# A change to a kernel

A Trainium2 kernel in raw Bass. Each change is traced through the code before it is run; then its result is given, and at the end why.

## The inputs

From the reference program:

~~~python
D_MODEL = 1024
BATCH = 1
SEQ = 512
DEPTH = 1
PLE_DIM = 256
N_HEADS = 8
HEAD_DIM = 64
N_KV_HEADS = 2
HEADS_PER_GROUP = N_HEADS // N_KV_HEADS
L_CMP = 32
D_STRIDE = 16
CMP_HIDDEN = 256
L_SLC = 64
N_SEL = 16
WINDOW = 512
Q_BLOCK = 128
N_BUCKETS = 32
MAX_EXACT = N_BUCKETS // 2
MAX_DISTANCE = 128
D_CONV = D_MODEL // 2
CONV_WIDTH = 31
D_FF = 2816
FFN_CONV_WIDTH = 3
EPS = 1e-6
NEG = -1e30
FORCE = 1e4
N_CONV_IN = 2 * D_CONV
N_Q = N_HEADS * HEAD_DIM
N_KV = 6 * N_KV_HEADS * HEAD_DIM
N_NSA_GATE = 3 * N_HEADS
N_MERGE = 2 * D_MODEL
N_IN = N_CONV_IN + N_Q + N_KV + N_NSA_GATE + N_MERGE
_first_inputs = first_inputs
_narrow_inputs = first_inputs
DEPTH_2 = 2
N_MIXERS = 2
N_HYENA = (DEPTH_2 + 1) // 2
N_RWKV = DEPTH_2 // 2
RMS_EPS = 1e-6
HY_ORDER = 2
HY_N_PROJ = HY_ORDER + 1
HY_SHORT_CONV = 3
HY_EMB = 33
HY_BANDS = (HY_EMB - 1) // 2
HY_FILTER_WIDTH = 64
HY_DECAY_TARGET = 1e-2
HY_FAST_DECAY_PCT = 0.3
HY_SLOW_DECAY_PCT = 1.5
RW_HEAD = 64
RW_DECAY_LORA = 64
def setup_inputs(seed=0):
    out = dict(first_inputs(seed))
    for name, value in second_inputs(seed + 1).items():
        if name != "x":
            out[name + "_2"] = value
    for name, value in third_inputs(seed + 2).items():
        if name != "x":
            out[name + "_3"] = value
    return out
def setup_inputs(seed=0):
    import zlib
    import numpy as np
    out = dict(_drawn_inputs(seed))
    spreads = {}
    factors = {}
    for name, (base, spread) in spreads.items():
        noise = np.random.default_rng([zlib.crc32(name.encode()), seed]).standard_normal(out[name].shape)
        drawn = base * np.exp(spread * noise) if base else spread * noise
        out[name] = jnp.asarray(drawn.astype(out[name].dtype))
    for name, factor in factors.items():
        out[name] = (out[name] * factor).astype(out[name].dtype)
    return out
~~~

## The kernel

This version passes the check below. Parts that the changes do not touch are left out, as marked.

~~~python
from contextlib import ExitStack
import numpy as np
import concourse.bass as bass
from concourse import mybir
ALU = mybir.AluOpType
ACT = mybir.ActivationFunctionType
F32 = mybir.dt.float32
F32R = mybir.dt.float32r
U32 = mybir.dt.uint32
AX = mybir.AxisListType.X
P = 128
SEQ = 512
D = 1024
KT = D // P
JT = SEQ // P
# ... lines 16 to 25 left out
        self.eng, self.sem, self.base, self.n = eng, sem, 0, 0
# ... lines 27 to 50 left out
        self.nc, self.aps, self.layout, self.ctx = nc, aps, layout, ctx
        self.weights = aps["weights"]
        self.total = self.weights.shape[0]
        self.first = 0
        self.cleared = []
        sb = self.sb
        self.ring = sb("weight_ring", [P, SLOTS, CHUNK])
# ... lines 58 to 66 left out
        at = self.layout["columns"][name][0]
        return self.cols[:, bass.ds(i + at, n)] if not isinstance(i, int) else self.cols[:, at + i:at + i + n]
    def con(self, name):
        at, n = self.layout["constants"][name]
# ... lines 71 to 77 left out
    def feed(self, sp, count, used, per=1, base=0):
# ... lines 79 to 91 left out
def stage(G, name, ctx, *semaphores):
    S = {s: G.nc.alloc_semaphore(f"{name}_{s}") for s in semaphores}
    def retire():
        for sem in G.cleared:
            G.nc.release_semaphore(sem)
        G.cleared = list(S.values())
        for sem in G.cleared:
            G.nc.gpsimd.sem_clear(sem)
    ctx.callback(retire)
    return S
# ... lines 102 to 122 left out
def project(pe, G, p, m, bank, rhs, k_tiles=KT, first_wait=None):
# ... lines 124 to 139 left out
def feed_forward(G, name, gain, taps, act_func, shift=0, keep=1.0):
# ... lines 141 to 145 left out
    with ExitStack() as ctx:
        S = stage(G, name, ctx, *RMS, "h_high", "h_split", "rounded", "split", "gate_val", "gate_free", "value_free", "centre", "tap",
                  "activated", "hidden", "tile_high", "tile_split", "down_used", "down_done", "added")
# ... lines 149 to 155 left out
        of = G.x if gain is None else G.hT
# ... lines 157 to 168 left out
        def _(pool):
            def low(p, i, h, up):
# ... lines 171 to 213 left out
        def _(act):
            def high(p, i, h, up):
# ... lines 216 to 315 left out
        at = 0
# ... lines 317 to 356 left out
TAPS = 31
# ... lines 358 to 400 left out
def front(G, T):
# ... lines 402 to 408 left out
    with ExitStack() as ctx:
        S = stage(G, "front", ctx, *RMS, "x_0", "x_1", "x_2", "x_3", "constants", "columns", "onehot", "looked_up", "rows_done", "stored",
                  "h_high", "h_split", "rounded", "split_by_pool", "split_by_dve", "split_ahead", "tile_done", "gate_done", "glu_done", "evacuated", "padded", "tap_done",
                  "gates_sum", "gates_done", "w2_copied", "hidden_sum", "hidden_bias", "hidden_done", "kv_sum", "kv_done",
                  "mg_sum", "mg_done", "conv_sum", "conv_mean", "centred", "conv_squared", "squares_sum", "var_done", "conv_root",
                  "conv_rstd", "scaled", "silu_done", "out_done", "mixed")
# ... lines 415 to 478 left out
        def _(pe):
# ... lines 480 to 489 left out
            def unit(n, bank, ready=None):
# ... lines 491 to 585 left out
        def _(act):
# ... lines 587 to 590 left out
            def high(n):
# ... lines 592 to 601 left out
            for n in range(18):
# ... lines 603 to 615 left out
                elif 12 <= n < 16:
                    m = n - 12
                    for odd in range(2):
                        of_rows = slice(64 * odd, 64 * odd + 64)
                        of = bass.AP(tensor=G.banks[of_rows, 4 + m, odd:odd + 1].tensor, offset=G.banks[of_rows, 4 + m, odd:odd + 1].offset,
# ... lines 621 to 676 left out
        def _(dve):
# ... lines 678 to 688 left out
            done = Link(dve, S["tap_done"])
# ... lines 690 to 692 left out
            def convolve(first, last):
                for n in range(first, last):
                    both, tap, t = n // (2 * TAPS), n % (2 * TAPS) // 2, n // (2 * TAPS) * 2 + n % 2
                    of, w = T.apad[:, t, tap:tap + SEQ], G.col("conv_w", t * TAPS + tap)
# ... lines 697 to 747 left out
def attention(G, T):
# ... lines 749 to 756 left out
    with ExitStack() as ctx:
        S = stage(G, "attn", ctx, "staged", "scored", "lowest", "expd", "turned", "copied", "weighed",
                  "inverted", "coefficient", "combined", "rounded", "split", "mg_sum", "mg_done")
# ... lines 760 to 833 left out
        def _(act):
            def high(f):
# ... lines 836 to 909 left out
        S = stage(G, "mix", ctx, "turned", "copied", "opened", "attn_done", "gated", "mixed", "mixed_high", "mixed_split",
                  "rounded", "split", "out_done", "added")
# ... lines 912 to 984 left out
def layer_embedding(G):
    nc = G.nc
    with ExitStack() as ctx:
        S = stage(G, "ple", ctx, *RMS, "p_loaded", "gate_sum", "gate_done", "embedded", "gated", "added")
# ... lines 989 to 993 left out
        def _(sp):
            sp.dma_start(pT[:, :, :], G.aps["pT"].rearrange("(k p) n -> p k n", p=P)).then_inc(S["p_loaded"], 16)
# ... lines 996 to 1032 left out
        S = stage(G, name, ctx, *RMS)
# ... lines 1034 to 1046 left out
def first_block(G):
    with ExitStack() as ctx:
        T = Shared()
        T.spread = G.nc.alloc_semaphore("bias_spread")
        T.W = G.sb("bias_tiles", [P, HEADS, BIAS_W], ctx=ctx)
        T.qT = G.sb("qT", [P, PER_GROUP, SEQ], ctx=ctx)
        T.kcol = G.sb("compress_columns", [P, 2, L_CMP // 2, GROUPS, N_CMP + 1], ctx=ctx)
        T.ksw = G.sb("keys_T", [P, 2, SEQ], ctx=ctx)
        T.vtok = G.sb("values", [P, JT, 256], ctx=ctx)
        T.gates = G.sb("branch_gates", [P, JT, 3 * HEADS], ctx=ctx)
        T.kcT = G.sb("compressed_keys_T", [P, N_CMP], ctx=ctx)
        T.vc = G.sb("compressed_values", [P, GROUPS * DH], ctx=ctx)
        T.h_parts = [G.sb("first_in_" + part, [P, KT, SEQ], F32R, ctx=ctx) for part in ("high", "low")]
        T.w_parts = [G.sb("first_weights_" + part, [P, 2, UNIT], F32R, ctx=ctx) for part in ("high", "low")]
# ... lines 1061 to 1064 left out
        T.o = G.sb("attn_out", [P, JT, SEQ], ctx=ctx)
        T.mgB = G.sb("merge_gates", [P, KT, SEQ], ctx=ctx)
# ... lines 1067 to 1105 left out
def lay_second(L, a):
    tile = lambda at, t: at + t * P + np.arange(P)
    wide = lambda v: np.concatenate([v, np.zeros((P - v.shape[0], v.shape[1]), np.float32)]) if v.shape[0] < P else v
# ... lines 1109 to 1141 left out
def hyena_filters(G, T):
    nc = G.nc
    with ExitStack() as ctx:
        S = stage(G, "filt", ctx, "decay_loaded", "layer_sum", "step", "sine_in", "sine_done", "filter_sum", "scaled", "added",
                  "spectra", "even_copied", "joined")
# ... lines 1147 to 1158 left out
        def _(sp):
            sp.dma_start(decay[:, :, :], G.aps["decay"].rearrange("(j p) n -> p j n", p=P)).then_inc(S["decay_loaded"], 16)
# ... lines 1161 to 1248 left out
def hyena_projection(G, T):
    nc = G.nc
    U_CHUNKS, X_CHUNKS = 4, 2
    with ExitStack() as ctx:
        S = stage(G, "hyin", ctx, *RMS, "edges", "tile_sum", "biased", "centre", "left", "right", "product", "h_high", "h_split", "rounded", "split")
# ... lines 1254 to 1288 left out
        def _(act):
            act.sem_inc(S["biased"], 8)
            def high(n):
# ... lines 1292 to 1310 left out
        def _(dve):
# ... lines 1312 to 1328 left out
            def u_chunk(p, i):
                for m in range(4):
                    n = 8 * i + 4 * p + m
                    convolve(p, i, m, n, c[:, m, :])
                    if m % 2:
                        dve.wait_ge(S["right"], 8 + n + 1)
                        dve.tensor_tensor(T.uT[:, 4 * i + 2 * p + m // 2, :], c[:, m - 1, :], c[:, m, :], ALU.mult)\
                           .then_inc(S["product"], 1)
                        dve.wait_ge(S["product"], 4 * i + 2 * p + m // 2 + 1)
# ... lines 1338 to 1342 left out
def hyena_convolution(G, T):
    nc = G.nc
    with ExitStack() as ctx:
        S = stage(G, "long", ctx, "turned", "copied", "spectra", "even_copied", "step", "joined", "product",
                  "back", "skipped", "gated", "out_done", "added")
# ... lines 1348 to 1362 left out
        def _(pe):
            for t in range(KT):
                of = parity(T.uT[:, t, :])
# ... lines 1366 to 1376 left out
            for m in range(KT):
                if m % 4 == 0:
                    pe.wait_ge(S["joined"], 8 if m else 6)
                    pe.wait_ge(S["product"], 8 if m else 4)
# ... lines 1381 to 1404 left out
        def _(dve):
            step = Link(dve, S["step"])
            def multiply(n):
# ... lines 1408 to 1421 left out
                for side, op in enumerate((ALU.add, ALU.subtract)):
                    step.mark(dve.tensor_tensor(k[:, 0, side, :], rr[:, 0, :], rr[:, 1, :], op))
                    ins = dve.tensor_tensor(k[:, 1, side, :], ri[:, 0, :], ri[:, 1, :], op)
                    ins.then_inc(S["product"], 1)
# ... lines 1426 to 1445 left out
        T = Shared()
        T.spectrum = G.sb("filter_spectrum", [P, 2, 2, 2, D], ctx=ctx)
        T.uT = G.sb("hyena_u_T", [P, KT, SEQ], ctx=ctx)
        T.x0T = G.sb("hyena_x0_T", [P, KT, SEQ], ctx=ctx)
# ... lines 1450 to 1452 left out
RW_CHUNK = 64
RW_N = 64
N_CHUNKS = SEQ // RW_CHUNK
LEVELS, FIRST_LEVEL = 6, 3
SUB = 1 << FIRST_LEVEL
LORA, GATE_LORA = 64, 128
RW_GN_EPS = RW_N * 1e-5
DECAY_SCALE = -float(np.exp(-0.5))
FWD, BWD = 0, 1
SPILLED = 7
def scan_masks():
    s, t = np.arange(P)[:, None], np.arange(P)[None]
    same = (s // RW_CHUNK) == (t // RW_CHUNK)
    out = []
    for l in range(FIRST_LEVEL, LEVELS):
        b = 1 << l
        m = ((s // (2 * b)) == (t // (2 * b))) & (s % (2 * b) >= b) & (t % (2 * b) < b)
        out += [m, m.T]
# ... lines 1471 to 1481 stand in the diff
    L.row_chunks(a["rw_w_k"][0])
    L.chunk(L.matrix(a["rw_w1"][0, 0]), L.matrix(a["rw_w1"][0, 1]), L.matrix(a["rw_a1"][0]), L.matrix(a["rw_g1"][0]), a["rw_g2"][0])
    L.chunk(wide(a["rw_w2"][0, 0]), wide(a["rw_w2"][0, 1]), np.roll(wide(a["rw_a2"][0]), LORA, 0))
# ... lines 1485 to 1493 left out
    same = np.arange(P)[:, None] // RW_N == np.arange(P)[None] // RW_N
    L.constant("mean64", same.astype(np.float32) / RW_N)
def spread(ap, n):
    return bass.AP(tensor=ap.tensor, offset=ap.offset, ap=[ap.ap[0], [0, n], ap.ap[1]])
def rwkv_projection(G, T):
# ... lines 1499 to 1506 left out
    RING, LRING, LBANKS = 4, 4, 6
# ... lines 1508 to 1510 left out
    with ExitStack() as ctx:
        S = stage(G, "rwin", ctx, *RMS, "neighbours", "edges", "delta", "lerped", "x_high", "x_low", "w_high", "w_low", "used", "summed_up",
                  "evacuated", "lora_in", "lora_used", "out_sum", "out_done", "g2_copied", "select", "raw", "keys_squared", "head_sum",
                  "floored", "rooted", "inverted", "norm_spread", "unit", "share", "mixed", "gained", "x_spilled", "unit_out",
                  "mixed_out", "gained_out", "v_out", *(f"staged_out_{m}" for m in range(KT)))
        sb = lambda name, shape, dt=F32: G.sb("rwin_" + name, shape, dt, ctx=ctx)
        xx, keys, kk, b = (sb(n, [P, KT, SEQ]) for n in ("xx", "k", "kk", "a"))
        staged = sb("staged", [P, KT, SEQ])
        x_parts = [sb("x_" + part, [P, RING, SEQ], F32R) for part in ("high", "low")]
        w_parts = [sb("weights_" + part, [P, 2, UNIT], F32R) for part in ("high", "low")]
# ... lines 1521 to 1528 left out
        xx_squares = lambda m: staged[:, m, :]
# ... lines 1530 to 1532 left out
        lora_at = {W0: (0, LORA), W1: (KT * LORA, LORA), A1: (2 * KT * LORA, LORA), G1: (3 * KT * LORA, GATE_LORA)}
        landed = lambda s: G.ring[:, G.slot(chunk_of(s)), s % 4 * UNIT:(s % 4 + 1) * UNIT]
        arrived = lambda eng, c: G.arrived(eng, c % 2, c // 2)
        @block.sync
# ... lines 1537 to 1542 stand in the diff
            for c in range(2):
                G.feed(sp, 1, S["w_low"], base=4 * c + 3)
                G.first += 1
            sp.wait_ge(S["g2_copied"], 1)
            G.feed(sp, 1, S["out_sum"], base=G1)
            G.first += 1
            sp.dma_start(heads_out, G.aps["head_select"][0:2 * KT, KT * 2 * KT:].rearrange("p (n t) -> p n t", n=2)).then_inc(S["select"], 16)
            for n in range(2 * KT):
                sp.wait_ge(S["out_done"], DECAY + n + 1)
                spill(n // 2, 5 + n % 2, staged[:, n % KT, :], f"staged_out_{n % KT}")
            G.feed(sp, 1, S["out_sum"], base=N_OUT - 1)
            G.first += 1
            for m in range(KT):
                sp.wait_ge(S["unit"], m + 1)
                spill(m, 2, kk[:, m, :], "unit_out")
# ... lines 1558 to 1560 left out
            for n, m in enumerate((*range(1, KT), 0)):
                sp.wait_ge(S["mixed"], n + 1)
                spill(m, 1, keys[:, m, :], "mixed_out")
            for m in range(KT):
                sp.wait_ge(S["evacuated"], KT + m + 1)
                spill(m, 0, staged[:, m, :], f"staged_out_{m}")
# ... lines 1567 to 1583 stand in the diff
            rms_pe(pe, G, S, xx, 7)
            def projection(q):
                for k in range(KT):
                    s = q * KT + k
# ... lines 1588 to 1590 left out
                    for m in range(KT):
                        if k == 0 and q == 2:
                            pe.wait_ge(S["evacuated"], KT + m + 1)
# ... lines 1594 to 1600 left out
            pe.wait_ge(S["evacuated"], KT)
            arrived(pe, LORA_CHUNK)
            w = G.ring[:, G.slot(LORA_CHUNK), :]
            for l, outs in enumerate(((A1,), (W0, W1), (G1,))):
                for k in range(KT):
                    pe.wait_ge(S["lora_in"], l * KT + k + 1)
                    for o in outs:
                        at, width = lora_at[o]
                        low = LORA if o == A1 else 0
# ... lines 1610 to 1623 left out
            for n in range(A2, N_OUT):
# ... lines 1625 to 1633 left out
                if n >= DECAY + KT:
                    m = n - DECAY - KT
                    pe.wait_ge(S["inverted"], 1)
                    if m >= 2:
                        pe.wait_ge(S["unit"], m - 1)
                    pe.matmul(G.banks[:, 6 + m % 2, :], spread_out(m), inverse, start=True, stop=True).then_inc(S["norm_spread"], 1)
            pe.wait_ge(S["out_done"], N_OUT)
            pe.wait_ge(S["unit"], KT)
# ... lines 1642 to 1644 left out
        def _(act):
# ... lines 1646 to 1668 left out
            for m in range(KT):
                act.wait_ge(S["summed_up"], m + 1)
                act.activation(keys[:, m, :], G.banks[:, m, :], ACT.Copy).then_inc(S["evacuated"], 1)
# ... lines 1672 to 1685 left out
            for n in range(A2, N_OUT):
                act.wait_ge(S["out_sum"], n + 1)
                of = G.banks[:, n % LBANKS, :]
# ... lines 1689 to 1704 left out
            for s in range(KT + 1, STEPS):
# ... lines 1706 to 1708 left out
                if s % KT == 0:
                    q = s // KT - 1
                    for m in range(KT):
                        act.wait_ge(S["summed_up"], q * KT + m + 1)
                        act.wait_ge(S[f"staged_out_{m}"], 16 * 2)
                        act.activation(staged[:, m, :], G.banks[:, m, :], ACT.Copy).then_inc(S["evacuated"], 1)
                        if m == 1:
                            w_high(s + 1)
            for m in range(KT):
                act.wait_ge(S["summed_up"], 2 * KT + m + 1)
                act.wait_ge(S[f"staged_out_{m}"], 16 * 3)
                act.activation(staged[:, m, :], G.banks[:, m, :], ACT.Copy).then_inc(S["evacuated"], 1)
        @block.vector
        def _(dve):
# ... lines 1723 to 1774 left out
            for m in range(KT):
                dve.wait_ge(S["evacuated"], m + 1)
# ... lines 1777 to 1787 left out
            for m in range(KT):
                dve.wait_ge(S["norm_spread"], m + 1)
                dve.tensor_tensor(kk[:, m, :], kk[:, m, :], G.banks[:, 6 + m % 2, :], ALU.mult).then_inc(S["unit"], 1)
                if m == 2:
                    w_low(KT + 1)
            for s in range(KT + 1, STEPS):
# ... lines 1794 to 1810 left out
                else:
                    dve.tensor_tensor(b[:, m, :], b[:, m, :], kk[:, m, :], ALU.mult).then_inc(S["gained"], 1)
            dve.tensor_tensor(b[:, 0, :], b[:, 0, :], kk[:, 0, :], ALU.mult).then_inc(S["gained"], 1)
        G.first += 8
def rwkv_scan(G, T):
    nc = G.nc
    HALVES = 2 * KT
    PER = dict(scanned=1, tails=1, exponents=1, sums_read=2, exps=1, operands=2, token_sum=3, token_done=3, gram_sum=8, gram_done=8,
               z_sum=6, z_done=6, x_sum=6, x_done=8, y_sum=8, y_done=8,
               block_masked=2, compacted=1, unit=1, spread_sum=1, spread_done=1, product=SUB - 1, small=SUB - 1, nv_sum=2, nv_done=2, ua_sum=2, ua_done=2,
               phi_sum=2, phi_done=2, psi_done=2, own_sum=1, own_done=1, read_sum=1, read_done=1, state_sum=6, state_done=6, past_sum=1,
# ... lines 1822 to 1828 stand in the diff
        NG = G.sb("scan_NG", [P, 2, 2, JT, 2, P], ctx=ctx)
        AR = G.sb("scan_AR", [P, 2, JT, 2, P], ctx=ctx)
        KB = G.sb("scan_KB", [P, 2, 2, SEQ], ctx=ctx)
# ... lines 1832 to 1834 left out
        X = G.sb("scan_X", [P, 2, 2, JT, P], ctx=ctx)
        Y = G.sb("scan_Y", [P, 2, 2, JT, P], ctx=ctx)
        NA = G.sb("scan_NA", [P, 2, 2, JT, P], ctx=ctx)
        tok = G.sb("scan_tok", [P, 2, 2, JT, P], ctx=ctx)
        compact = G.sb("scan_compact", [P, 2 * JT, SUB], ctx=ctx)
        factor = G.sb("scan_factor", [P, SUB, 2 * JT, SUB], ctx=ctx)
        small = G.sb("scan_small", [P, 2 * JT, SUB], ctx=ctx)
        product = G.sb("scan_product", [P, 2 * JT, SUB], ctx=ctx)
        vt = G.sb("scan_v", [P, JT, P], ctx=ctx)
        pe_end = G.sb("scan_decay", [P, 2, N_CHUNKS], ctx=ctx)
        state = G.sb("scan_state", [P, 2, N_CHUNKS, RW_N], ctx=ctx)
        bonus = G.sb("scan_bonus", [P, SEQ], ctx=ctx)
        masks = G.sb("scan_masks_sb", list(G.aps["scan_masks"].shape), ctx=ctx)
        block = ctx.enter_context(nc.Block())
        B = lambda d, n: G.banks[:, 4 * d + n, :]
        Z = lambda d, h: KB[:, d, h, 0:JT * RW_CHUNK]
        added = lambda b: b[:, JT * RW_CHUNK:]
        def opened(x, l, d):
            return x.rearrange("p j (n e s) -> p j n e s", e=2, s=1 << l)[:, :, :, d, :]
        def joined(z, l):
            return z[:, 0:JT * RW_CHUNK].rearrange("p (j n s) -> p j n s", j=JT, s=1 << l)
# ... lines 1856 to 1864 stand in the diff
        order = [list(range(N_CHUNKS)), list(range(N_CHUNKS))[::-1]]
        heads = [slice(0, RW_N), slice(RW_N, P)]
        inv, F, E1, E2 = (ex[:, n, :] for n in range(4))
        final = lambda d: F if d == FWD else ex[:, 4, :]
        r, k, kk, b, v = (ld[:, n, :] for n in range(5))
        def needer(eng):
            return lambda u, name, n: eng.wait_ge(S[name], PER[name] * u + n)
# ... lines 1872 to 1878 stand in the diff
                    sp.wait_ge(S["v_sum"], i)
                    sp.wait_ge(S["bonus_done"], i)
# ... lines 1881 to 1886 stand in the diff
        @block.tensor
        def _(pe):
            need = needer(pe)
            pe.wait_ge(S["masks_loaded"], 16)
            def tokens(u):
                d = u % 2
                need(u, "operands", 1)
                for n, of in enumerate((AR[:, d, :, 0, :], hat[:, d, 0, :], hat[:, d, 1, :])):
                    for j in range(JT):
                        src = of[:, j, :] if n == 0 else of[:, j * P:(j + 1) * P]
# ... lines 1897 to 1921 left out
            def spread_blocks(u):
# ... lines 1923 to 1926 left out
                mm.then_inc(S["spread_sum"], 1)
# ... lines 1928 to 1949 left out
            def values_carried(u):
                d, i = u % 2, u // 2
                pe.wait_ge(S["v_done"], i + 1)
                for h in range(2):
# ... lines 1954 to 1957 left out
                    mm.then_inc(S["nv_sum"], 1)
            def solved(u):
                d = u % 2
                for h in range(2):
# ... lines 1962 to 1965 left out
                    mm.then_inc(S["ua_sum"], 1)
            def transitions(u):
                d = u % 2
                need(u, "ua_done", 2)
                pe.sem_inc(S["go"], 1)
# ... lines 1971 to 1997 left out
            def state_step(u, n):
# ... lines 1999 to 2004 left out
                pe.sem_inc(S["go"], 1)
                for h in range(2):
                    of = psi[heads[h], d, order[d][0], :] if n == 1 else state[heads[h], d, n, :]
# ... lines 2008 to 2010 left out
            def past(u):
# ... lines 2012 to 2015 left out
                pe.sem_inc(S["go"], 1)
                for n in range(1, N_CHUNKS):
                    c = order[d][n]
                    for h in range(2):
                        of = psi[heads[h], d, order[d][0], :] if n == 1 else state[heads[h], d, n, :]
# ... lines 2021 to 2066 left out
        def _(act):
            need = needer(act)
            def ends(u):
                d = u % 2
                need(u, "exponents", 1)
                act.activation(pe_end[:, d, :], F[:, RW_CHUNK - 1::RW_CHUNK], ACT.Exp, scale=DECAY_SCALE).then_inc(S["sums_read"], 1)
# ... lines 2073 to 2079 left out
            def tokens(u):
                d = u % 2
                for n in range(3):
                    need(u, "token_sum", n + 1)
                    of = B(d, 1 + n).rearrange("p (j t) -> p j t", j=JT)
# ... lines 2085 to 2096 left out
            def turned(u, l):
                d = u % 2
                for h in range(2):
                    need(u, "y_sum", 2 * (l - FIRST_LEVEL + 1) + h + 1)
                    act.activation(Y[:, d, h, :, :], B(d, 2 + h).rearrange("p (j t) -> p j t", j=JT), ACT.Copy).then_inc(S["y_done"], 1)
            def values_carried(u):
                d = u % 2
                for h in range(2):
                    need(u, "nv_sum", h + 1)
                    act.activation(NA[:, d, h, :, 0:RW_N], B(d, 2 + h)[:, 0:JT * RW_N].rearrange("p (j v) -> p j v", j=JT), ACT.Copy)\
                       .then_inc(S["nv_done"], 1)
            def solved(u):
                d = u % 2
                for h in range(2):
                    need(u, "ua_sum", h + 1)
                    act.activation(X[:, d, h, :, :], B(d, h).rearrange("p (j t) -> p j t", j=JT), ACT.Copy, scale=-1.0)\
                       .then_inc(S["ua_done"], 1)
# ... lines 2114 to 2116 left out
            def factors(u):
                need(u, "spread_sum", 1)
                act.activation(factor[:, :, :, :], B(1 - u % 2, 0).rearrange("p (n m c) -> p n m c", n=SUB, m=2 * JT), ACT.Copy)\
                   .then_inc(S["spread_done"], 1)
# ... lines 2121 to 2139 left out
                    sides()
                    whole(u + 1)
                turned(u, LEVELS - 1)
                solved(u)
# ... lines 2144 to 2150 stand in the diff
                if i:
                    dve.wait_ge(S["bonus_stored"], 16 * i)
                dve.scalar_tensor_tensor(out=bonus[:, :], in0=r, scalar=G.col("rw_r_k", i), in1=k, op0=ALU.mult, op1=ALU.mult)\
                   .then_inc(S["bonus_in"], 1)
            def summed(u):
# ... lines 2156 to 2158 left out
                dve.tensor_tensor_scan(F, reset, ld[:, 5 + d, :], 0.0, ALU.mult, ALU.add).then_inc(S["scanned"], 1)
            def exponents(u):
                d = u % 2
                lw = ld[:, 5 + d, :]
                total = F[:, RW_CHUNK - 1::RW_CHUNK]
                total = bass.AP(tensor=total.tensor, offset=total.offset, ap=[total.ap[0], total.ap[1], [0, RW_CHUNK]])
# ... lines 2165 to 2182 left out
            def masked(u, w):
                d = u % 2
                for h in range(2):
                    for jp in range(2):
                        need(u, "gram_sum", 4 * w + 2 * h + jp + 1)
                        dve.tensor_tensor((MH, NG)[w][:, d, h, 2 * jp:2 * jp + 2, :, :].rearrange("p j w t -> p j (w t)"),
                                          B(d, 2 * h + jp).rearrange("p (j n) -> p j n", j=2), spread(gram_mask(d, w), 2),
                                          ALU.mult).then_inc(S["gram_done"], 1)
            def compacted(u):
                d = u % 2
                wide = lambda h: Y[:, d, h, :, :]
                for h in range(2):
                    need(u, "gram_done", 2 * h + 2)
                    dve.tensor_tensor(wide(h), MH[:, d, h, :, 0, :], spread(same_sub, JT), ALU.mult).then_inc(S["block_masked"], 1)
                need(u, "block_masked", 2)
                dve.tensor_reduce(compact[:, :, :], Y[:, d, :, :, :].rearrange("p h j (n c) -> p (h j) c n", c=SUB), AX, ALU.add)\
                   .then_inc(S["compacted"], 1)
                one = bass.AP(tensor=unit_sub.tensor, offset=unit_sub.offset, ap=[unit_sub.ap[0], [0, 2 * JT], unit_sub.ap[1]])
                dve.tensor_copy(small[:, :, :], one).then_inc(S["unit"], 1)
            def substituted(u):
                d = u % 2
                need(u, "spread_done", 1)
                need(u, "unit", 1)
                for step in range(SUB - 1):
                    k = SUB - 1 - step if d == FWD else step
                    to = slice(0, k) if d == FWD else slice(k + 1, SUB)
                    n = to.stop - to.start
                    if step:
                        need(u, "small", step)
                    column = small[:, :, k:k + 1]
                    column = bass.AP(tensor=column.tensor, offset=column.offset, ap=[column.ap[0], column.ap[1], [0, n]])
                    dve.tensor_tensor(product[:, :, to], factor[:, to, :, k].rearrange("p n m -> p m n"), column, ALU.mult)\
                       .then_inc(S["product"], 1)
                    need(u, "product", step + 1)
                    dve.tensor_tensor(small[:, :, to], small[:, :, to], product[:, :, to], ALU.add).then_inc(S["small"], 1)
                need(u, "small", SUB - 1)
                for h in range(2):
                    of = small[:, h * JT:(h + 1) * JT, :]
                    of = bass.AP(tensor=of.tensor, offset=of.offset, ap=[of.ap[0], of.ap[1], [0, P // SUB], of.ap[2]])
                    mask = bass.AP(tensor=same_sub.tensor, offset=same_sub.offset, ap=[same_sub.ap[0], [0, JT], [SUB, P // SUB], [1, SUB]])
                    dve.tensor_tensor(X[:, d, h, :, :].rearrange("p j (n c) -> p j n c", c=SUB), of, mask, ALU.mult).then_inc(S["x_done"], 1)
# ... lines 2224 to 2257 left out
            def state_step(u, n):
# ... lines 2259 to 2262 left out
                for h in range(2):
                    ins = dve.tensor_tensor(state[heads[h], d, n + 1, :], B(d, 2 + h)[heads[h], n * RW_N:(n + 1) * RW_N],
                                            psi[heads[h], d, order[d][n], :], ALU.add)
                ins.then_inc(S["state_done"], 1)
            def past(u):
# ... lines 2268 to 2270 left out
                span = slice(RW_CHUNK, SEQ) if d == FWD else slice(0, SEQ - RW_CHUNK)
# ... lines 2272 to 2275 left out
            def bonus_times_value(i):
                dve.wait_ge(S["bonus_sum"], i + 1)
                dve.scalar_tensor_tensor(out=bonus[:, :], in0=B(FWD, 1), scalar=float(RW_N), in1=v, op0=ALU.mult, op1=ALU.mult)\
                   .then_inc(S["bonus_done"], 1)
            summed(0)
# ... lines 2281 to 2286 stand in the diff
                    masked(u, 0)
                    compacted(u)
                if behind:
# ... lines 2290 to 2320 left out
def rwkv_output(G, T):
# ... lines 2322 to 2324 left out
    with ExitStack() as ctx:
        S = stage(G, "rwout", ctx, "select", "x_loaded", *(f"bonus_in_{s}" for s in range(RING)), "rounded", "split", "mean_sum", "centred",
                  "squared", "var_sum", "floored", "rooted", "inverted", "gate_sum", "gate_copied", "offset", "norm_spread", "scaled",
                  "plus", "gated", "y_high", "y_split", "out_done", "added")
# ... lines 2329 to 2340 left out
        def _(sp):
            def load_bonus(m):
                sp.dma_start(bonus[:, m % RING, :], T.bonus_dram.ap()[m]).then_inc(S[f"bonus_in_{m % RING}"], 16)
            sp.dma_start(select[:, :], G.aps["head_select"][:, 0:KT * 2 * KT]).then_inc(S["select"], 16)
            sp.dma_start(heads_out[:, :], G.aps["head_select"][0:2 * KT, KT * 2 * KT:]).then_inc(S["select"], 16)
# ... lines 2346 to 2429 left out
        def _(dve):
# ... lines 2431 to 2434 left out
            dve.tensor_scalar(inverse[:, :], G.banks[0:2 * KT, 0, :], 1.0 / RW_N, RW_GN_EPS, ALU.mult, ALU.add).then_inc(S["floored"], 1)
# ... lines 2436 to 2460 left out
def rwkv(G):
    nc = G.nc
    with ExitStack() as ctx:
        T = Shared()
        T.spill = nc.dram_tensor("rwkv_operands", [KT, P, SPILLED * SEQ], F32, kind="Internal")
        T.bonus_dram = nc.dram_tensor("rwkv_bonus", [KT, P, SEQ], F32, kind="Internal")
        T.x_dram = nc.dram_tensor("rwkv_residual", [KT, P, SEQ], F32, kind="Internal")
        T.sg = G.sb("rwkv_gate", [P, SEQ], ctx=ctx)
        T.g2 = G.sb("rwkv_g2", [P, D], ctx=ctx)
# ... lines 2470 to 2478 left out
M_HEADS, M_DIM = 4, 512
# ... lines 2480 to 2489 left out
    at = 4 * M_WIDTH
# ... lines 2491 to 2532 left out
    for n, at in (("hq", hq), ("hf", hq + D), ("hg", hq + 3 * D), ("ga", hq + 4 * D), ("gb", hq + 5 * D)):
# ... lines 2534 to 2541 left out
def mlstm(G, T):
    nc = G.nc
    UNITS = 16
    with ExitStack() as ctx:
        S = stage(G, "mlstm", ctx, "loaded", "if_sum", "if_done", "magnitude", "exp_done", "log_done", "step", "rows_done",
                  "floor_in", "floor_done", "pairs_sum", "spread_sum", "spread_done", "x_high", "x_split", "rows_zeroed", "rows_rounded", "rows_split",
                  "picked", "edges", "rounded", "split", "used", "biased", "conv_done", "silu_done", "v_sum", "v_done", "o_sum", "o_done",
                  "diag_done", "weights_done", "score_sum", "weighed", "den_sum", "num_sum", "inverted", "y_done", "mean_done", "centred",
                  "squared", "rooted", "var_in", "gated", "turned", "head_done")
        nM = G.sb("minus_max", [P, M_HEADS, SEQ], ctx=ctx)
        ucol = G.sb("gate_columns", [P, N_PAIRS + JT, M_HEADS], ctx=ctx)
        masks = G.sb("third_masks_sb", list(G.aps["third_masks"].shape), ctx=ctx)
        wif = G.sb("gate_w", [P, KT * 2 * M_HEADS], ctx=ctx)
        small = G.sb("gate_small", [M_HEADS, 4 * JT], ctx=ctx)
# ... lines 2556 to 2571 left out
        def _(sp):
            sp.dma_start(wif[:, :], G.aps["w_if"]).then_inc(S["loaded"], 16)
            sp.dma_start(masks[:, :], G.aps["third_masks"]).then_inc(S["loaded"], 16)
            for at in (0, 32):
                sp.dma_start(brows[at:at + M_HEADS, :, :], G.aps["bias_rows3"].rearrange("h (s n) -> h s n", s=3)).then_inc(S["loaded"], 16)
# ... lines 2577 to 2593 left out
        def _(pe):
            def columns(h, s):
                for m in range(4):
# ... lines 2597 to 2600 left out
                    if s == 1:
                        pe.wait_ge(S["spread_done"], M_HEADS + 1)
# ... lines 2603 to 2640 left out
            for h in range(M_HEADS):
                if h == M_HEADS - 1:
                    pe.wait_ge(S["spread_done"], 1)
                bank = 4 + h % 3
                pe.matmul(G.banks[:, bank, :], pick[:, h * P:(h + 1) * P], nm, start=True, stop=True).then_inc(S["spread_sum"], 1)
# ... lines 2646 to 2682 left out
        def _(act):
# ... lines 2684 to 2697 left out
            act.activation(T.pick[:, :], masks[:, SEQ + P:SEQ + P + M_HEADS * P], ACT.Copy).then_inc(S["picked"], 1)
# ... lines 2699 to 2701 left out
            for n, to in enumerate((ig, fg)):
                act.wait_ge(S["if_sum"], n + 1)
                act.activation(to, G.banks[0:M_HEADS, 4 + n, :], ACT.Identity, bias=G.col("m_if_bias", n)[0:M_HEADS, :]).then_inc(S["if_done"], 1)
# ... lines 2705 to 2712 left out
            for h in range(M_HEADS):
                act.wait_ge(S["spread_sum"], h + 1)
                act.activation(nM[:, h, :], G.banks[:, 4 + h % 3, :], ACT.Copy).then_inc(S["spread_done"], 1)
            act.wait_ge(S["pairs_sum"], 1)
            act.activation(ucol[:, :, :], G.banks[:, 7, 0:4 * (N_PAIRS + JT)].rearrange("p (q h) -> p q h", h=M_HEADS), ACT.Copy)\
               .then_inc(S["spread_done"], 1)
            act.wait_ge(S["rows_split"], 1)
            for h in range(M_HEADS):
# ... lines 2721 to 2727 left out
                act.wait_ge(S["spread_done"], M_HEADS + 1)
                for a in range(JT):
                    for j in range(a, JT):
                        of = dg[:, a, :] if j == a else nM[:, h, j * P:(j + 1) * P]
# ... lines 2732 to 2753 left out
        def _(dve):
            step = Link(dve, S["step"])
            def convolve(h, s):
                for m in range(4):
# ... lines 2758 to 2761 left out
                    for tap in range(M_TAPS):
                        of = z[:, m, tap:tap + SEQ]
# ... lines 2764 to 2779 left out
            low = T.brows[32:32 + M_HEADS, :, :]
            dve.tensor_tensor(low, brows[32:32 + M_HEADS, :, :], low.bitcast(F32), ALU.subtract).then_inc(S["rows_split"], 1)
# ... lines 2782 to 2804 left out
            for h in range(M_HEADS):
                convolve(h, 1)
                dve.wait_ge(S["spread_done"], M_HEADS + 1)
                for a in range(JT):
                    dve.tensor_tensor(dg[:, a, :], nM[:, h, a * P:(a + 1) * P], masks[:, SEQ:SEQ + P], ALU.add).then_inc(S["diag_done"], 1)
# ... lines 2810 to 2835 left out
def hgrn(G, T):
    nc = G.nc
    HH = 4
    IN = 7
    ALL = IN + 2
    UNITS = 16
    PER = dict(q_done=4, f_done=4, f_ready=4, k_done=4, v_sum=4, v_done=4, g_done=4,
# ... lines 2843 to 2847 left out
    with ExitStack() as ctx:
        S = stage(G, "hgrn", ctx, "loaded", "go", "rounded", "split", "used", *PER)
# ... lines 2850 to 2852 left out
        masks = G.sb("hgrn_masks", [P, IN * P], U32, ctx=ctx)
# ... lines 2854 to 2859 left out
        def diagonal(e):
            of = w[:, e, 0, :]
# ... lines 2862 to 2865 left out
        def needer(eng, i):
            return lambda name, n: eng.wait_ge(S[name], PER[name] * i + n)
# ... lines 2868 to 3238 left out
def kernel(**inputs):
# ... lines 3240 to 3243 left out
    aps = {n: nc.dram_tensor(n, v.shape, mybir.dt.from_np(v.dtype), kind="ExternalInput").ap() for n, v in arrays.items()}
    aps["out"] = nc.dram_tensor("out", (D, SEQ), F32, kind="ExternalOutput").ap()
# ... lines 3246 to 3248 left out
~~~

## The check

Each version is built for the chip and then run in the instruction-level simulator with its race detector on. The run must end, and the outputs must be finite and agree with the reference within bounds. A version can fail by a data race, a semaphore race, a deadlock, NaN or inf, wrong values, a read of memory that it has not written, or a refusal by the build. The simulator fills memory that was never written with NaN and refuses most reads of bytes that still belong to an earlier tile.

## Change 1, to the kernel above

~~~diff
--- before.py
+++ after.py
@@ -1471,11 +1471,11 @@
     for before, upto in ((same & (s < t), same & (s <= t)), (same & (s > t), same & (s >= t))):
         before, upto = before.astype(np.float32), upto.astype(np.float32)
         out += [-before, upto, before, upto]
-    out.append(np.broadcast_to((np.arange(SEQ) % RW_CHUNK != 0)[None], (P, SEQ)))
     out.append(np.tile(np.eye(RW_N), (2, 1)))
     block = s // SUB == t // SUB
     out += [block, s % SUB == np.arange(SUB)[None]]
     out += [block & (s % SUB == n) for n in range(SUB)]
+    out.append(np.broadcast_to((np.arange(SEQ) % RW_CHUNK != 0)[None], (P, SEQ)))
     return np.concatenate([o.astype(np.float32) for o in out], 1)
 def lay_rwkv(L, a):
     wide = lambda v: np.concatenate([v, np.zeros((P - v.shape[0], v.shape[1]), np.float32)])
@@ -1537,6 +1537,9 @@
         def _(sp):
             def spill(m, n, of, sem):
                 sp.dma_start(T.spill.ap()[m, :, n * SEQ:(n + 1) * SEQ], of).then_inc(S[sem], 16)
+            def spill_tiles(first, last, n, of, sem):
+                to = T.spill.ap()[first:last + 1, :, n * SEQ:(n + 1) * SEQ].rearrange("t p n -> p t n")
+                sp.dma_start(to, of[:, first:last + 1, :]).then_inc(S[sem], 16)
             sp.dma_start(T.x_dram.ap().rearrange("t p n -> p t n"), G.x[:, :, :]).then_inc(S["x_spilled"], 16)
             sp.dma_start(select[:, :], G.aps["head_select"][:, 0:KT * 2 * KT]).then_inc(S["select"], 16)
             first = G.first
@@ -1567,17 +1570,19 @@
             for c in range(2):
                 G.feed(sp, 1, S["w_low"], base=2 * KT + 4 * c + 3)
                 G.first += 1
-            for n, m in enumerate((*range(1, KT), 0)):
-                sp.wait_ge(S["gained"], n + 1)
-                spill(m, 3, b[:, m, :], "gained_out")
-            for m in range(KT):
-                sp.wait_ge(S["evacuated"], 2 * KT + m + 1)
-                spill(m, 4, staged[:, m, :], "v_out")
+            for done, first, last in ((4, 1, 4), (7, 5, 7), (8, 0, 0)):
+                sp.wait_ge(S["gained"], done)
+                spill_tiles(first, last, 3, b, "gained_out")
+            for first, last in ((0, 2), (3, 5), (6, 7)):
+                sp.wait_ge(S["evacuated"], 2 * KT + last + 1)
+                spill_tiles(first, last, 4, staged, "v_out")
             sp.wait_ge(S["x_spilled"], 16)
             for m in range(KT):
                 sp.wait_ge(S[f"staged_out_{m}"], 16 * 3)
-            for sem in ("unit_out", "mixed_out", "gained_out", "v_out"):
+            for sem in ("unit_out", "mixed_out"):
                 sp.wait_ge(S[sem], 16 * KT)
+            for sem in ("gained_out", "v_out"):
+                sp.wait_ge(S[sem], 16 * 3)
             G.first = first
         @block.tensor
         def _(pe):
@@ -1822,7 +1827,7 @@
                past_done=1)
     PER_TURN = dict(decays_loaded=16, loaded=16, bonus_in=1, bonus_sum=1, bonus_done=1, bonus_stored=16, v_sum=1, v_done=1)
     with ExitStack() as ctx:
-        S = stage(G, "scan", ctx, "masks_loaded", "go", *PER, *PER_TURN)
+        S = stage(G, "scan", ctx, "masks_loaded", "reset_loaded", "go", *PER, *PER_TURN)
         ld = G.sb("scan_in", [P, SPILLED, SEQ], ctx=ctx)
         ex = G.x[:, 0:5, :]
         MH = G.sb("scan_MH", [P, 2, 2, JT, 2, P], ctx=ctx)
@@ -1856,9 +1861,10 @@
         at = 2 * (LEVELS - FIRST_LEVEL) * P
         level_mask = lambda l, d: masks[:, (2 * (l - FIRST_LEVEL) + d) * P:(2 * (l - FIRST_LEVEL) + d + 1) * P]
         gram_mask = lambda d, w: masks[:, at + (2 * d + w) * 2 * P:at + (2 * d + w + 1) * 2 * P]
-        reset = masks[:, at + 8 * P:at + 8 * P + SEQ]
-        eye = masks[:, at + 8 * P + SEQ:at + 8 * P + SEQ + RW_N]
-        at_sub = at + 8 * P + SEQ + RW_N
+        eye = masks[:, at + 8 * P:at + 8 * P + RW_N]
+        at_sub = at + 8 * P + RW_N
+        at_reset = at_sub + P + SUB + SUB * P
+        reset = masks[:, at_reset:at_reset + SEQ]
         same_sub = masks[:, at_sub:at_sub + P]
         unit_sub = masks[:, at_sub + P:at_sub + P + SUB]
         pick = lambda n: masks[:, at_sub + P + SUB + n * P:at_sub + P + SUB + (n + 1) * P]
@@ -1872,7 +1878,7 @@
         @block.sync
         def _(sp):
             need = needer(sp)
-            sp.dma_start(masks[:, :], G.aps["scan_masks"]).then_inc(S["masks_loaded"], 16)
+            sp.dma_start(masks[:, at_reset:], G.aps["scan_masks"][:, at_reset:]).then_inc(S["reset_loaded"], 16)
             for i in range(KT):
                 if i:
                     need(2 * i - 1, "operands", 2)
@@ -1881,6 +1887,8 @@
                 of = T.spill.ap()[i].rearrange("p (a n) -> p a n", a=SPILLED)
                 sp.dma_start(ld[:, 5:7, :], of[:, 5:7, :]).then_inc(S["decays_loaded"], 16)
                 sp.dma_start(ld[:, 0:5, :], of[:, 0:5, :]).then_inc(S["loaded"], 16)
+                if i == 0:
+                    sp.dma_start(masks[:, 0:at_reset], G.aps["scan_masks"][:, 0:at_reset]).then_inc(S["masks_loaded"], 16)
                 sp.wait_ge(S["bonus_done"], i + 1)
                 sp.dma_start(T.bonus_dram.ap()[i], bonus[:, :]).then_inc(S["bonus_stored"], 16)
             sp.wait_ge(S["bonus_stored"], 16 * KT)
@@ -2144,7 +2152,7 @@
         @block.vector
         def _(dve):
             need = needer(dve)
-            dve.wait_ge(S["masks_loaded"], 16)
+            dve.wait_ge(S["reset_loaded"], 16)
             tiles = lambda a: a.rearrange("p (j t) -> p j t", j=JT)
             def bonus_product(i):
                 dve.wait_ge(S["loaded"], 16 * (i + 1))
@@ -2281,6 +2289,7 @@
             exponents(0)
             bonus_product(0)
             operands(0)
+            dve.wait_ge(S["masks_loaded"], 16)
             for u in range(HALVES + 1):
                 here, behind, ahead = u < HALVES, u > 0, u + 1 < HALVES
                 if here:
~~~

### Trace

1. The diff, in order.
 - `scan_masks`: the reset block (SEQ wide) moves from after the gram masks to the end.
 - `rwin` sync: new `spill_tiles`, which writes tiles first..last of one field of `T.spill`.
 - `rwin` sync: the eight `gained` spills become three, and the eight `v_out` spills become three. The final waits on those two semaphores become 16*3.
 - `scan` stage: new semaphore `reset_loaded`.
 - `scan`: the offsets `eye`, `at_sub`, `at_reset` and `reset` change.
 - `scan` sync: the mask load is split. The reset part is first, and the rest follows the two `ld` loads of turn 0.
 - `scan` vector: the first wait is on `reset_loaded`, and `masks_loaded` is waited after `operands(0)`.

2. Do the mask offsets match the new layout? FIRST_LEVEL=3 and LEVELS=6 give three levels of two 128-wide masks, 768 columns, so `at` = 2*3*128 = 768. The gram masks are two turns of four blocks, 1024 columns, ending at 1792 = at + 8P. `eye` is `np.tile(np.eye(64), (2, 1))`, [128, 64], at 1792..1855. Then at_sub = 1856, and `block` is 128 wide, 1856..1983. `s % SUB == np.arange(SUB)[None]` is [128, 8], 1984..1991. The eight picks take 1024 columns, 1992..3015. at_reset = 1856 + 128 + 8 + 1024 = 3016. The reset block fills 3016..3527, with total width 3528. The total is unchanged, so the `masks` tile built from the shape is unchanged. `pick(7)` ends at 3016, exactly where reset begins. Every name finds its own data.

3. Are both loads together a full cover? `masks[:, at_reset:]` takes 3016..3527 and `masks[:, 0:at_reset]` takes 0..3015. They are disjoint and complete, with equal shapes on both sides. Each has its own semaphore, reaching 16 once, so no wait can be met by a mixture of the two DMAs. That matters because the Trainium skill's DMA page says a shared semaphore in flight can fill early.

4. Who reads the masks before the second load lands? The tensor engine opens with `pe.wait_ge(S["masks_loaded"], 16)`, which is unchanged, so the picks are covered there. On the vector engine, `summed(0)` scans with `reset`, covered by `reset_loaded` 16. `exponents(0)` shows only `lw`, `total` and later lines left out. `bonus_product(0)` reads `r`, `k` and the `rw_r_k` column, no mask. `operands(0)` is left out; its printed outputs are AR, `hat` and KB, built from `ld` and `ex`. The printed mask readers are `masked`, `compacted` and `substituted`, first called within the loop, after `dve.wait_ge(S["masks_loaded"], 16)`. The ACT functions printed are copies and exponentials with no mask operand.

5. Can the late mask load close a cycle? In turn 0 sync issues the reset load, then skips every wait under `if i`, then issues `ld[:, 5:7]`, `ld[:, 0:5]` and the remaining masks. Only then comes `wait_ge(S["bonus_done"], 1)`. `bonus_done` 1 needs `bonus_sum` from PE, which needs `masks_loaded`, already issued. DVE reaches its `masks_loaded` wait after `operands(0)`. Could `operands(0)` or `exponents(0)` need PE or ACT work that needs DVE later? ACT `ends` needs `exponents`, incremented before; nothing in the new wait depends on later DVE work. Turns 1..7 issue no mask load. No cycle.

6. Are the grouped `gained` spills reading finished tiles? The removed loop took m = 1, 2, ..., 7, 0 at counts 1..8. The final `tensor_tensor(b[:, 0, :], ...)` confirms tile 0 is last. The new triples are done=4 for tiles 1..4, done=7 for 5..7, and done=8 for tile 0. Tile m has count m, so tile 4 has count 4 and tile 7 has count 7. Tile 0 has count 8. All increments come from DVE in program order and ride on the producing instruction. The spilled b tiles are not rewritten afterwards in the printed lines: 1812 writes tile m once, and the last write is tile 0.

7. And `v_out`? ACT's last loop increments `evacuated` once for each m, on top of 16 from the two earlier rounds (8 in `keys`, 8 in `staged`). Tile m is ready at 16 + m + 1. The groups wait for 19 (0..2), 22 (3..5) and 24 (6..7). Tile 2 is 19, tile 5 is 22, tile 7 is 24. While the first group is read, ACT writes tiles 3 and up, so nothing overlaps. Before each overwrite ACT waits `staged_out_m` 48, which counts spills issued earlier in sync, not the changed ones.

8. Do shapes and destinations fit? `T.spill` is [8, 128, 3584]. The slice [first:last+1, :, 512n:512n+512] rearranged to `p t n` gives [128, count, 512], against `b[:, first:last+1, :]` of [128, count, 512]. DRAM steps are 3584, 458752 and 1, three dims. The partition is dim 0 on the SBUF side, as the DMA page requires. The leading dim is 128, so all 16 engines serve. With 2 KiB runs, 128*4/16 = 32 rows per engine plus a completion is far below 65,535. For the single tile 0 the middle dim is 1, still the same shape on both sides. `x_dram` uses the same rearrangement. Fields 3 and 4 of the DRAM tensor share no bytes with fields 0, 1, 2, 5 and 6, and the groups are disjoint in t.

9. Do the completion counts match? There are three DMAs at 16 for each semaphore: 48 = 16*3. A lower figure would leave data in flight when `scan` reads `T.spill`; a higher one would hang. `unit_out` and `mixed_out` still have eight each, waited at 128. `gained_out` and `v_out` appear at no other printed wait. Does batching delay something sync owes others? All weight feeds come before the `gained` waits, and the only work after is spills and final waits, so DVE and ACT never wait on a postponed increment.

10. Does the extra semaphore fit? It comes in through `stage`, which keeps the previous stage's set until this one retires. `rwin` has around fifty and `scan` around fifty, under the 256 on the core, of which some are reserved. `reset_loaded` is cleared with the others in `retire`, after its DMA was waited by DVE.

11. Weighing. Counts, offsets, shapes and ordering all close. The riskiest new access is a mask read before the second load, and `dve.wait_ge(S["masks_loaded"], 16)` ahead of the loop together with PE's opening wait closes it for every printed reader. The residue is in the left-out bodies of `exponents` and `operands`, whose purpose does not call for a mask. The forecast is a pass.

Verdict before the run: it passes the check (chance of passing: 93 in 100).

### Result

The version failed with a data race.

~~~text
RaceCondition: Single-core race (core 0)
READ(weight_ring) without proper synchronization with prior op WRITE(weight_ring) that updates weights_landed_0 to 528, but this READ only waited on weights_landed_0 >= 512. The prior op is SDMA packets on HWDGE queue of SP (qSPDynamicHW) engines 0,1,2,3,4,5,6,7,8,9,10,11,12,13,14,15 (#97 on engine 0).
Prior Instruction I-8359 :  SP DMACopy out=[dt.float32@weight_ring_set:[[8192, 128], [1, 4096]], R64[SP_bcreg0_lo:SP_bcreg0_hi]] in=[dt.float32@weights_set:R[SP_tmp_8357][[4096, 128], [1, 4096]], R64[SP_bcreg0_lo:SP_bcreg0_hi]] queue=qSPDynamicHW mode=Copy oob_is_err=True cce_op=AluOpType.bypass single_packet=False ant_dge_precooked=True  update:S[weights_landed_0]+=16
Current Instruction I-10964 : ACT Activation wait:S[weights_landed_0]>=64 out=[dt.float32r@rwin_weights_high_set:[[2048, 128], [1, 1024]]] in=[dt.float32@weight_ring_set:[[8192, 128], [1, 1024]], 0, 1, 0] func=ActivationFunctionType.Copy  update:S[rwin_w_high]++1
~~~

## Trying a fix

The ACT copy I-10964, writing `rwin_weights_high`, itself waits for `weights_landed_0` >= 64. The detector credits that read with 512, whereas the SP load I-8359 of the ring slot brings the count to 528, its 33rd increment of 16. In `rwin`, sync saves `first = G.first`, but the change reuses `first` as a loop variable in both grouped spill loops. The last tuple (6, 7) leaves 6, so `G.first = first` stores 6 before the PE, ACT and DVE bodies are traced. The likely wait is then 16 * (6 // 2 + 1) = 64; 528 fits a true start of 64. Later stages would start from 14 after `G.first += 8`. Both loops need other names, so the saved value survives. `spill_tiles` keeps its local parameter `first`, which is harmless.

~~~diff
--- before.py
+++ after.py
@@ -1571,10 +1571,10 @@
                 G.feed(sp, 1, S["w_low"], base=2 * KT + 4 * c + 3)
                 G.first += 1
-            for done, first, last in ((4, 1, 4), (7, 5, 7), (8, 0, 0)):
+            for done, low, high in ((4, 1, 4), (7, 5, 7), (8, 0, 0)):
                 sp.wait_ge(S["gained"], done)
-                spill_tiles(first, last, 3, b, "gained_out")
-            for first, last in ((0, 2), (3, 5), (6, 7)):
-                sp.wait_ge(S["evacuated"], 2 * KT + last + 1)
-                spill_tiles(first, last, 4, staged, "v_out")
+                spill_tiles(low, high, 3, b, "gained_out")
+            for low, high in ((0, 2), (3, 5), (6, 7)):
+                sp.wait_ge(S["evacuated"], 2 * KT + high + 1)
+                spill_tiles(low, high, 4, staged, "v_out")
             sp.wait_ge(S["x_spilled"], 16)
             for m in range(KT):
~~~

With `low` and `high` as loop names, `G.first = first` restores the value saved before the feeds, so the engines should wait for the chunks that sync really loaded, and the later `G.first += 8` starts from the right place. No count, tile or semaphore changes. The first fault stopped the run in `rwin`, so the split mask load in `scan` may be unproved; a mask read in the left-out parts of `exponents` or `operands` is the main remaining risk. Chance of passing: 93 in 100.

The patched version passed the check.

The run confirms the renaming: the patched version passes in the simulator, mask split and grouped spills included, though it was not run on a chip. The body that turns `G.first` into a wait is left out, so the formula with 6 // 2 is inferred; the wait for 64 itself is in the message, and the renaming does not rest on the formula. The patch cures the fault, adds no wait and gives up no part of the change. The two loops were renamed together, so neither renaming was tested alone. Giving the saved counter another name, at `first = G.first` and `G.first = first`, would mend it too.

## Why change 1 failed

The rule that decides the case is Python scoping in the code: a `for` target is an ordinary local of its function and keeps its last value after the loop. Before the change the replaced loops bound only `n` and `m`, so the saved counter survived to the restore. A chip would be harmed: by the Trainium skill's DMA page only the full completion count means that the data has landed, so ACT could split old or partly written weights.

The trace in hindsight. No step visited the line `G.first = first`, which stands unchanged just below the new loops. Steps 6 and 7 ran those loops by hand for counts and tiles but treated `first` as a fresh local. Step 9 then cleared the batching because "All weight feeds come before the `gained` waits", and did not ask whether anything after the loops used state from before them. Its words "the only work after is spills and final waits" are false, because the restore of `G.first` comes after too, and so is the claim in step 11 that ordering closes. The printed code showed both ends: `first = G.first` after the `select` load, and the restore at the end of the body. `landed` and `arrived` serve the other engines' weight reads, so the harm lay outside the lines that the diff touched.

The mask offsets, the tile counts and the 16*3 totals hold and are not what failed. Step 11's residue, mask readers in `exponents` and `operands`, was the wrong place to leave the doubt; the patched version passed with those bodies untouched.

To carry over. When a change adds loop targets or other assignments inside a kernel-building function, check each new name against values saved earlier and read later in that same scope, above all a saved counter such as `G.first` from which other engines' slots and waits are computed.
